# A change to a kernel

A Trainium2 kernel in raw Bass. Each change is traced through the code before it is run; then its result is given, and at the end why.

## The inputs

From the reference program:

~~~python
D_MODEL = 1024
BATCH = 1
SEQ = 256
DEPTH = 2
N_A_LAYERS = DEPTH // 2
N_B_LAYERS = DEPTH - N_A_LAYERS
Q_BLOCK = 128
NEG_INF = -1e30
NORM_EPS = 1e-6
NSA_HEADS = 16
NSA_GROUPS = 4
NSA_HPG = NSA_HEADS // NSA_GROUPS
NSA_DH = 64
CMP_BLOCK = 32
CMP_STRIDE = 16
CMP_HIDDEN = 256
SLC_BLOCK = 64
SLC_TOP = 16
WINDOW = 512
FORCE_SCORE = 1e4
NSA_IN_WIDTH = NSA_HEADS * NSA_DH + 6 * NSA_GROUPS * NSA_DH + 3 * NSA_HEADS
MLA_HEADS = 8
QK_NOPE = 128
QK_ROPE = 64
MLA_V = 128
Q_LORA = 384
KV_LORA = 256
ROPE_THETA = 10000.0
FFN_HIDDEN = -(-8 * D_MODEL // (3 * 256)) * 256
_gather_bg = jax.vmap(jax.vmap(lambda src, idx: src[idx]))
N_MIXERS = 2
D_FF = 2816
CONV_WIDTH = 31
N_HEADS = 8
HEAD_DIM = 64
QK_WIDTH = N_HEADS * 2 * HEAD_DIM
V_WIDTH = N_HEADS * 2 * HEAD_DIM
RMS_EPS = 1e-6
SUBLN_EPS = 1e-5
LN_EPS = 1e-5
N_CONV_LAYERS = (DEPTH + 1) // 2
N_ATTN_LAYERS = DEPTH // 2
_drawn_inputs = setup_inputs
def setup_inputs(seed=0):
    out = dict(first_inputs(seed))
    for name, value in second_inputs(seed + 1).items():
        if name != "x":
            out[name + "_2"] = value
    return out
def setup_inputs(seed=0):
    import zlib
    import numpy as np
    out = dict(_drawn_inputs(seed))
    spreads = {}
    factors = {'a_attn_norm': 3.271,
     'a_q_norm': 7.081,
     'a_kcmp_norm': 8.0,
     'a_kslc_norm': 8.0,
     'a_kwin_norm': 8.0,
     'a_cmp_pos_k': 8.0,
     'a_cmp_pos_v': 4.598,
     'a_cmp_k_b1': 8.0,
     'a_cmp_v_b1': 8.0,
     'kv_norm': 7.716,
     'kv_c_norm': 7.987,
     'kv_k_norm': 8.0,
     'b_attn_norm': 8.0,
     'b_q_a_norm': 8.0,
     'b_q_norm': 8.0,
     'conv_b_pw1_2': 21.299,
     'conv_ln_b_2': 22.686,
     'attn_lambda_q1_2': 30.94,
     'attn_subln_g_2': 21.968,
     'ffn_norm_pre_2': 6.706,
     'ffn_norm_post_2': 8.0,
     'mix_norm_pre_2': 4.996,
     'mix_norm_post_2': 6.871,
     'conv_b_dw_2': 8.0,
     'conv_ln_g_2': 8.0,
     'conv_b_pw2_2': 8.0,
     'attn_lambda_q2_2': 8.0,
     'attn_lambda_k2_2': 8.0}
    for name, (base, spread) in spreads.items():
        noise = np.random.default_rng([zlib.crc32(name.encode()), seed]).standard_normal(out[name].shape)
        drawn = base * np.exp(spread * noise) if base else spread * noise
        out[name] = jnp.asarray(drawn.astype(out[name].dtype))
    for name, factor in factors.items():
        out[name] = (out[name] * factor).astype(out[name].dtype)
    return out
~~~

## The kernel

This version passes the check below. Parts that the changes do not touch are left out, as marked.

~~~python
from contextlib import ExitStack
import numpy as np
import concourse.bass as bass
from concourse import mybir
ALU = mybir.AluOpType
ACT = mybir.ActivationFunctionType
F32 = mybir.dt.float32
F32R = mybir.dt.float32r
AX = mybir.AxisListType.X
P = 128
T = 256
NT = T // P
D = 1024
DC = D // P
EPS = 1e-6
LN_EPS = 1e-5
SUBLN_EPS = 1e-5
H1, G1, DH = 16, 4, 64
CMP_BLOCK, CMP_STRIDE, CMP_HIDDEN = 32, 16, 256
NCMP = (T - CMP_BLOCK) // CMP_STRIDE + 1
GJ = G1 * NCMP
IN_W = H1 * DH + 6 * G1 * DH + 3 * H1
COL_KC, COL_VC, COL_KS, COL_VS, COL_KW, COL_VW, COL_G = (H1 * DH + i * G1 * DH for i in range(7))
H2, NOPE, ROPE, VD = 8, 128, 64, 128
QL, KVL = 384, 256
QK = NOPE + ROPE
FF = 2816
# ... lines 28 to 38 stand in the diff
PITCH = UNIT // DC
U_IN, U_CMP, U_OUT, U_F1 = 0, 7, 10, 13
U_KVA, U_QA, U_KVB, U_QB, U_MO, U_F2 = 35, 36, 37, 39, 41, 44
U_F3, U_PW1, U_PW2, U_F4, U_F5 = 66, 88, 94, 97, 119
U_QKV, U_WO, U_F6, U_END = 141, 149, 152, 174
UNITS = U_END + 2
# ... lines 45 to 51 stand in the diff
    CO[_n] = _at
    _at += _w
NCOLS = _at
RO = {"kpe": 0, "qpe": 64, "lambda": 128}
NROWS = 128 + 4 * 64
KO, _at = {}, 0
for _n, _w in (("ident", 128), ("ones", 128), ("causal", 512), ("mask", 512), ("dist", 512),
# ... lines 59 to 90 left out
        before = max([last.get(b, -1) for row in banks for b in row])
# ... lines 92 to 107 left out
RSTD = {n: i for i, n in enumerate(
# ... lines 109 to 111 left out
NITEM = {"nsa": 2 * H1, "mla": H2, "diff": 2 * H3}
# ... lines 113 to 120 left out
FUNITS = [U_F1, U_F2, U_F3, U_F4, U_F5, U_F6]
POST_PIECES = [4, 3, 4, 4, 3, 4]
POST_BASE = [sum(POST_PIECES[:k]) for k in range(6)]
AFTER_POST = (5, 6, 7, 8, 9)
def item_blocks(kind, i):
    if kind == "nsa":
        return [(b, k) for b in range(2) for k in range(i % 2 + 1)]
# ... lines 128 to 134 stand in the diff
            return ctx.enter_context(nc.sbuf_tensor(name, shape, dt))
        def sem(name):
            return ctx.enter_context(nc.semaphore(name))
        raw = sb("raw", [P, 2, UNIT])
        whi = sb("whi", [P, 2, UNIT], F32R)
        wlo = sb("wlo", [P, 2, UNIT], F32R)
        x = sb("x", [P, NT, D])
        xn = sb("xn", [P, NT, D])
        hthi = sb("hthi", [P, DC, T], F32R)
        htlo = sb("htlo", [P, DC, T], F32R)
        proj = sb("proj", [P, 7168])
        tr = sb("tr", [P, 8192])
        att = sb("att", [P, 3072])
# ... lines 148 to 150 left out
        cols = sb("cols", [P, NCOLS])
# ... lines 152 to 168 left out
        bank = [ctx.enter_context(nc.psum_tensor(f"bank{i}", [P, 512], F32)) for i in range(8)]
        acc, tp, gub = bank[0:4], bank[4:6], bank[6:8]
        ident = const[:, KO["ident"]:KO["ident"] + P]
        ones = const[:, KO["ones"]:KO["ones"] + P]
        def col(name, i=0):
            return cols[:, CO[name] + i:CO[name] + i + 1]
        biasc = wide[:, :, :].rearrange("p a n -> p (a n)")[:, 0:NCONST - NKEEP]
        p1 = proj[:, 0:NT * IN_W].rearrange("p (t n) -> p t n", t=NT)
        kv = proj[:, 0:4096].rearrange("p (t h n) -> p t h n", t=NT, h=H2)
# ... lines 178 to 198 stand in the diff
        sq1 = att[:, 0:NT * 24 * 64].rearrange("p (t n) -> p t n", t=NT)
        blk = tr[:, 6144:6144 + 1920]
        kd = tr[:, 6144:8192].rearrange("p (t g d n) -> p t g d n", t=NT, g=8, d=2)
        pct = [xn[0:GJ, :, :].rearrange("p t n -> p (t n)").rearrange("p (h n) -> p h n", h=H1),
               tr[0:GJ, 6144:8192].rearrange("p (h n) -> p h n", h=H1)]
        kc2 = xn[:, :, :].rearrange("p t n -> p (t n)").rearrange("p (v a b n) -> p v a b n", v=2, a=2, b=2)
        hx = att[0:GJ, 1024:1536]
        sc_cmp = [att[:, 0:H1 * GJ], proj[:, NT * IN_W:NT * IN_W + H1 * GJ]]
        pr_cmp = [att[:, 1024:1024 + H1 * GJ], att[:, 2048:2048 + H1 * GJ]]
# ... lines 208 to 229 left out
        s_ldx, s_ldc, s_ldk, s_ldr = sem("x_loaded"), sem("cols_loaded"), sem("const_loaded"), sem("rows_loaded")
        s_ldi, s_ldbc = sem("identity_loaded"), sem("compressed_bias_loaded")
        s_lda = [sem("piece_a_loaded_0"), sem("piece_a_loaded_1")]
        s_ldb = [sem("piece_b_loaded_0"), sem("piece_b_loaded_1")]
        s_ldw = [sem("wide_loaded_0"), sem("wide_loaded_1")]
        s_hia, s_hib = sem("hi_a_done"), sem("hi_b_done")
        s_loa, s_lob = sem("lo_a_done"), sem("lo_b_done")
        s_usea, s_useb = sem("piece_a_used"), sem("piece_b_used")
        s_act, s_dve = sem("act_own"), sem("dve_own")
        s_x = sem("x_updated")
        s_std, s_rs = sem("std_done"), sem("rstd_done")
        s_gu, s_cgu = sem("gate_up_scaled"), sem("pw1_scaled")
        s_fin = sem("ffn_bank_finished")
        s_tr = sem("transposed")
        s_tf = [sem("transpose_bank_taken_0"), sem("transpose_bank_taken_1")]
        s_thi = sem("operand_hi_done")
        s_eva, s_evd = sem("step_taken_by_act"), sem("step_taken_by_dve")
        s_silu, s_hf, s_hh, s_hid = sem("silu_done"), sem("hidden_full"), sem("hidden_hi"), sem("hidden_done")
        s_fg = sem("gained_output_ready")
        s_half = sem("first_tile_done")
        s_sco, s_bia, s_exp, s_prob = sem("scores_done"), sem("scores_biased"), sem("exp_done"), sem("probs_done")
        s_pv = sem("values_summed")
        s_oh, s_ol, s_od = sem("output_hi_done"), sem("output_lo_done"), sem("output_taken")
# ... lines 253 to 265 stand in the diff
        block = ctx.enter_context(nc.Block())
        def pw1_ready(eng, u, m, c):
            if m == 0:
                eng.wait_ge(s_pw, sum(1 for w in PW1 for mm, q in enumerate(w) if mm == 0 and q % 2 and q <= 2 * c + 1))
            elif m == 1:
                eng.wait_ge(s_usea, u + 1)
            else:
                eng.wait_ge(s_useb, u + 1)
        @block.sync
        def _(sp):
            sp.dma_start(const[:, 0:P], const_d[:, 0:P]).then_inc(s_ldi, 16)
            sp.dma_start(x[:, :, :], x_d.rearrange("(t p) n -> p t n", p=P)).then_inc(s_ldx, 16)
            sp.dma_start(raw[:, 0, 0:UA], stream[0, :, 0:UA]).then_inc(s_lda[0], 16)
            sp.dma_start(cols[:, :], cols_d).then_inc(s_ldc, 16)
            sp.dma_start(raw[:, 0, UA:UNIT], stream[0, :, UA:UNIT]).then_inc(s_ldb[0], 16)
            sp.dma_start(raw[:, 1, 0:UA], stream[1, :, 0:UA]).then_inc(s_lda[1], 16)
            sp.dma_start(raw[:, 1, UA:UNIT], stream[1, :, UA:UNIT]).then_inc(s_ldb[1], 16)
            sp.dma_start(const[:, P:], const_d[:, P:NKEEP]).then_inc(s_ldk, 16)
            sp.dma_start(rows[:, :], rows_d[0].partition_broadcast(P)).then_inc(s_ldr, 16)
            sp.dma_start(biasc, const_d[:, NKEEP:NCONST]).then_inc(s_ldbc, 16)
            with sp.Fori(1, UNITS // 2) as i:
                for j in range(2):
                    sp.wait_ge(s_loa, i * 2 + (j - 1))
                    sp.dma_start(raw[:, j, 0:UA], stream[i * 2 + j, :, 0:UA]).then_inc(s_lda[j], 16)
                    sp.wait_ge(s_lob, i * 2 + (j - 1))
                    sp.dma_start(raw[:, j, UA:UNIT], stream[i * 2 + j, :, UA:UNIT]).then_inc(s_ldb[j], 16)
# ... lines 292 to 294 left out
            for j in range(2):
                sp.wait_ge(s_x, 4 * UPDATES - 2 + 2 * j)
                sl = slice(j * 512, (j + 1) * 512)
                sp.dma_start(out_d.rearrange("(t p) n -> p t n", p=P)[:, :, sl], x[:, :, sl]).then_inc(s_out, 16)
            sp.wait_ge(s_out, 32)
        @block.gpsimd
        def _(pool):
# ... lines 302 to 305 left out
            nc.gpsimd.memset(kcz[0:64, 1, :], 0.0)
            zero_halves().then_inc(ev["kz_zeroed"], 1)
            for n in range(7):
# ... lines 309 to 330 stand in the diff
                    k = {2: 0, 4: 1, 5: 2, 6: 3}[n]
                    pool.wait_ge(s_fg, POST_BASE[k] + POST_PIECES[k])
                if n == 4:
                    zero_halves().then_inc(ev["kz_zeroed"], 1)
                pool.dma_start(wide[:, n % 2, :], wide_d[n].partition_broadcast(P)).then_inc(s_ldw[n % 2], 16)
        @block.scalar
        def _(act):
            n = dict(own=0, thi=0)
            def own(ins):
                n["own"] += 1
                ins.then_inc(s_act, 1)
                act.wait_ge(s_act, n["own"])
# ... lines 343 to 348 left out
            def hi_b(u, i=0):
                s = u % 2
                act.wait_ge(s_ldb[s], i * 16 + 16 * (u // 2 + 1))
                if u >= 2:
                    act.wait_ge(s_useb, i * 2 + (u - 1))
                nc.scalar.activation(whi[:, s, UA:UNIT], raw[:, s, UA:UNIT], ACT.Copy).then_inc(s_hib, 1)
            def step(u, dst=None, m=None, first=False):
# ... lines 356 to 359 left out
                if dst is not None:
                    banks = plan[u][0]
                    act.wait_ge(s_useb, u + 1)
                    if m is not None:
                        act.wait_ge(s_rs, RSTD[f"n{m}"] + 1)
# ... lines 365 to 368 left out
            def evict(u, dst, m):
                banks = plan[u][0]
                act.wait_ge(s_useb, u + 1)
                act.wait_ge(s_rs, RSTD[f"n{m}"] + 1)
# ... lines 373 to 377 left out
            def sqrt(name, cnt, dim, eps, at=0):
                if RSTD[name] >= 1:
                    act.wait_ge(s_rs, RSTD[name])
                r = vcmp.shape[0] if name == "kcmp" else P
                nc.scalar.activation(std[0:r, at:at + cnt], ss[0:r, at:at + cnt], ACT.Sqrt,
                                     scale=1.0 / dim, bias=eps).then_inc(s_std, 1)
# ... lines 384 to 392 left out
            def operand(name, chunks, free, after_first=None, out=hthi):
                if free:
                    act.wait_ge(s_useb, free)
# ... lines 396 to 419 left out
            def post_ffn(k, f):
                sqrt_table()
                for n_, q in enumerate((0, 2, 1, 3)):
                    if n_ < 3:
                        act.wait_ge(s_fin, 3 * FUNITS.index(f) + n_ + 1)
                    else:
                        act.wait_ge(s_useb, f + FC)
# ... lines 427 to 430 left out
            def mixer_out(first):
                for w in range(3):
# ... lines 433 to 440 left out
                    for t in range(NT):
                        at = 8 + 3 * t + w
# ... lines 443 to 448 left out
            def attention(kind):
                base, cnt = ITEM0[kind], NITEM[kind]
                def post(i):
# ... lines 452 to 458 left out
                    if kind == "diff":
                        act.wait_ge(s_pv, g + 1)
                        nc.scalar.activation(diff_o[:, i % 2, (i // 2) * P:(i // 2 + 1) * P], gub[g % 2][:, 0:P], ACT.Copy)
                        at = (i % 2) * H3 + i // 2
# ... lines 463 to 466 left out
                for i in range(cnt + LAG):
# ... lines 468 to 470 left out
                    if i < cnt:
# ... lines 472 to 474 left out
                        for b in range(2):
                            ins = nc.scalar.activation(s_pr[:, g % 2, b, 0:nk], s_sc[:, g % 2, b, 0:nk], ACT.Exp,
                                                       bias=nmax[:, g % 2, b:b + 1],
# ... lines 478 to 521 left out
            for q in range(4):
                ins = nc.scalar.activation(att[:, q * GJ:(q + 1) * GJ], tp[r % 2][:, q * GJ:(q + 1) * GJ], ACT.Identity,
                                           bias=col("b1", q))
# ... lines 525 to 607 left out
            def q_squares(u):
                act.wait_ge(s_eva, plan[u][2])
                act.wait_ge(s_evd, plan[u][3])
                for t in range(NT):
                    for h in range(4 * (u - U_QB), 4 * (u - U_QB) + 4):
                        at = 6144 + (4 * t + h % 4) * QK
# ... lines 614 to 636 left out
            for r in range(4):
                rr = RD["k2"] + r
                act.wait_ge(s_tr, rr + 1)
                nc.scalar.activation(kT2[:, 2 * r:2 * r + 2, :], tp[rr % 2][:, :].rearrange("p (a n) -> p a n", a=2),
                                     ACT.Copy, scale=col("knope")).then_inc(s_tf[rr % 2], 1)
# ... lines 642 to 651 left out
            hi_a(U_F2 + 1)
            operand("op_f2", [(c, col("ffn_norm", 8 + c)) for c in range(DC)], U_F2)
            ffn(1, 3)
            hi_a(U_F3 + 1)
            operand("op_f3", [(c, col("ffn_pre", c)) for c in range(DC)], U_F3)
# ... lines 657 to 662 stand in the diff
                hi_a(u + 1)
                if w == 0:
                    norm(5)
                for q in chunks:
                    if q % 2:
                        c = q // 2
# ... lines 669 to 685 stand in the diff
                act.wait_ge(ev["lny_ready"], q + 1)
                for c in (2 * q, 2 * q + 1):
                    ins = nc.scalar.activation(conv_s[:, c, :], conv_c[:, c, :], ACT.Silu, scale=col("ln_g", c),
                                               bias=col("ln_b", c))
                own(ins)
                h = slice(2 * q, 2 * q + 2)
                nc.scalar.activation(hthi[:, h, :], conv_s[:, h, :], ACT.Copy).then_inc(ev["conv_hi"], 1)
# ... lines 693 to 728 left out
        def _(pe):
# ... lines 730 to 747 left out
            def operand_ahead(name, src, there):
# ... lines 749 to 751 left out
                def ready(k):
# ... lines 753 to 767 left out
            def norm_rows(name, m):
                r = RD[name]
                pe.wait_ge(s_rs, RSTD[f"n{m}"] + 1)
# ... lines 771 to 775 left out
            def taken(name, cnt):
                last = RD[name] + cnt - 1
                for r in (last - 1, last):
                    pe.wait_ge(s_tf[r % 2], r // 2 + 1)
            def step(u, k0=0, ready=None):
# ... lines 781 to 803 left out
                ins.then_inc(s_useb, 1)
            def step_by_tile(u, hi, lo, k0):
# ... lines 806 to 809 left out
                for t in range(NT):
# ... lines 811 to 824 left out
                    ins.then_inc(s_useb if t else s_half, 1)
            def gate_up_first(f, ready):
                s = f % 2
                pe.wait_ge(s_loa, f + 1)
                for k in range(DC):
                    ready(k)
                    for half in range(2):
                        out, at = gub[0][:, half * T:(half + 1) * T], half * 1024 + k * P
                        nc.tensor.matmul(out, whi[:, s, at:at + P], hthi[:, k, :], start=k == half == 0, stop=False,
                                         skip_group_check=True)
                        nc.tensor.matmul(out, whi[:, s, at:at + P], htlo[:, k, :], start=False, stop=False,
                                         skip_group_check=True)
                        ins = nc.tensor.matmul(out, wlo[:, s, at:at + P], hthi[:, k, :], start=False, stop=k == DC - 1,
                                               skip_group_check=True)
                ins.then_inc(s_usea, 1)
            def gate_up(f, c, i=0, halfway=None):
                s, b = (f + c) % 2, c % 2
                pe.wait_ge(s_loa, i * 2 + (f + c + 1))
                for half in range(2):
                    for k in range(DC):
                        if halfway is not None and half == 0 and k == DC // 2:
                            halfway()
                        at = half * 1024 + k * P
# ... lines 848 to 850 left out
            def down(f, fi, c, i=0, start=False, stop=False):
# ... lines 852 to 854 left out
                for j in range(2):
                    for t in range(NT):
                        lhs, sl = slice(t * P, (t + 1) * P), slice(UA + j * 512, UA + (j + 1) * 512)
                        nc.tensor.matmul(acc[2 * t + j][:, :], hidhi[:, b, lhs], whi[:, s, sl], start=start, stop=False,
                                         skip_group_check=True)
                        nc.tensor.matmul(acc[2 * t + j][:, :], hidhi[:, b, lhs], wlo[:, s, sl], start=False, stop=False,
                                         skip_group_check=True)
# ... lines 862 to 877 left out
            def down_prev(f, fi, i):
# ... lines 879 to 881 left out
                for t in range(NT):
                    for j in range(2):
                        lhs, sl = slice(t * P, (t + 1) * P), slice(UA + j * 512, UA + (j + 1) * 512)
                        for a, w in ((hidhi, whi), (hidhi, wlo), (hidlo, whi)):
                            ins = nc.tensor.matmul(acc[2 * t + j][:, :], a[:, 1, lhs], w[:, s, sl], start=False, stop=False,
                                                   skip_group_check=True)
                ins.then_inc(s_useb, 1)
            def attention(kind):
                base, cnt = ITEM0[kind], NITEM[kind]
# ... lines 891 to 960 left out
            pe.wait_ge(s_ldi, 16)
# ... lines 962 to 972 left out
            for w in range(3):
                u = U_CMP + w
                s = u % 2
                for m in range(12 if w < 2 else 8):
# ... lines 977 to 985 left out
                    at = slice(m * CMP_HIDDEN, (m + 1) * CMP_HIDDEN)
                    ins = mm3(acc[2 + v][0:GJ, 0:CMP_HIDDEN], blkhi[:, mv], blklo[:, mv], whi[:, s, at], wlo[:, s, at],
                              e % 16 == 0, e % 16 == 15)
                    if e == 30:
                        ins.then_inc(s_useb, 1)
                    if m == 7:
                        ins.then_inc(s_usea, 1)
                if w < 2:
                    ins.then_inc(s_useb, 1)
# ... lines 995 to 1009 left out
            for t in range(NT):
                for c in range(H1 // 2):
                    at = (c % 4) * 2 * GJ
# ... lines 1013 to 1052 left out
            pe.wait_ge(ev["qpe_ready"], 1)
            rounds("qpe", 2, P, lambda q: [(P, P, qpe[:, t, 2 * c:2 * c + 2, :].rearrange("p a n -> p (a n)"))
                                           for c in (2 * q, 2 * q + 1) for t in range(NT)])
            taken("qpe", 2)
            attention("mla")
            pe.wait_ge(s_ol, 16)
            for u in range(U_MO, U_MO + 3):
# ... lines 1060 to 1065 stand in the diff
                s = u % 2
                pe.wait_ge(s_loa, u + 1)
                for m, q in enumerate(chunks):
                    if m == 2:
# ... lines 1070 to 1072 left out
                    for k in range(DC):
                        if q == 0:
                            ready(k)
                        at = m * 1024 + k * P
                        ins = mm3(gub[(q // 2) % 2][:, (q % 2) * T:(q % 2 + 1) * T], whi[:, s, at:at + P],
                                  wlo[:, s, at:at + P], hthi[:, k, :], htlo[:, k, :], k == 0, k == DC - 1)
                        if len(chunks) == 2 and m == 1 and k == 0:
                            pe.wait_ge(s_lob, u + 1)
                            ins.then_inc(s_useb, 1)
                    if m == 0 and q % 2:
                        ins.then_inc(s_pw, 1)
                    if m == 1:
                        ins.then_inc(s_usea, 1)
                    if m == 2:
# ... lines 1087 to 1119 stand in the diff
                step(u)
            ffn(3, 6)
            ffn(4, 7)
            step(U_QKV, ready=x_operand("op_qkv", 8))
            for u in range(U_QKV + 1, U_QKV + 8):
                step(u)
                if u - U_QKV in QK3:
                    name, first = QK3[u - U_QKV]
                    at = 0 if name == "q3" else 1024
# ... lines 1129 to 1141 left out
        def _(dve):
            n = dict(own=0)
            V = nc.vector
            def own(ins):
                n["own"] += 1
                ins.then_inc(s_dve, 1)
                dve.wait_ge(s_dve, n["own"])
# ... lines 1149 to 1158 left out
            def step(u, dst=None, m=None, first=False, between=None):
# ... lines 1160 to 1165 left out
                dve.wait_ge(s_useb, u + 1)
                if dst is not None:
                    evict(u, dst, m)
            def evict(u, dst, m=None):
                banks = plan[u][0]
                dve.wait_ge(s_useb, u + 1)
# ... lines 1172 to 1189 left out
            def rstd(name, cnt, r=P, at=0):
                dve.wait_ge(s_std, RSTD[name] + 1)
                V.reciprocal(rs[0:r, at:at + cnt], std[0:r, at:at + cnt]).then_inc(s_rs, 1)
                dve.wait_ge(s_rs, RSTD[name] + 1)
# ... lines 1194 to 1196 left out
            def copied_rows(name):
                r = RD[name]
                dve.wait_ge(s_tr, r + 1)
                V.tensor_copy(rb[:, :], tp[r % 2][:, 0:T]).then_inc(s_tf[r % 2], 1)
# ... lines 1201 to 1213 left out
            def ffn(fi, m):
                f = FUNITS[fi]
                def chunk(j, i=0, first=False):
# ... lines 1217 to 1228 left out
                    dve.wait_ge(s_useb, i * 2 + (f + j - 1))
# ... lines 1230 to 1238 left out
            def add_ffn(f):
                for j in range(2):
                    for t in range(NT):
                        if j + t < 2:
                            dve.wait_ge(s_fin, 3 * FUNITS.index(f) + 2 * j + t + 1)
                        else:
                            dve.wait_ge(s_useb, f + FC)
                        sl = slice(j * 512, (j + 1) * 512)
                        V.tensor_tensor(x[:, t, sl], x[:, t, sl], acc[2 * t + j][:, :], ALU.add).then_inc(s_x, 1)
            def post_ffn(k, row):
# ... lines 1249 to 1259 left out
                V.tensor_tensor(ss[:, 0:2], ss[:, 8:12].rearrange("p (t j) -> p t j", j=2)[:, :, 0],
                                ss[:, 8:12].rearrange("p (t j) -> p t j", j=2)[:, :, 1], ALU.add).then_inc(s_phs, 1)
# ... lines 1262 to 1267 left out
                for j in range(2):
                    for t in range(NT):
                        add_scaled(t, slice(j * 512, (j + 1) * 512)).then_inc(s_x, 1)
# ... lines 1271 to 1311 left out
            def attention(kind):
                base, cnt = ITEM0[kind], NITEM[kind]
                def bias(i):
# ... lines 1315 to 1321 left out
                    if kind == "mla":
                        mask = const[:, KO["mask"]:KO["mask"] + 512].rearrange("p (t n) -> p t n", t=2)
                        for b in range(2):
                            at = 16 + 8 * b + i
# ... lines 1326 to 1374 left out
            def blocks():
                dve.wait_ge(s_tf[(RD["kcvc"] + 1) % 2], (RD["kcvc"] + 1) // 2 + 1)
                for v in range(2):
                    for half in range(2):
                        src = kc2[:, v, :, :, :].rearrange("p a b n -> p (a b) n").rearrange("p g (j c r) -> p g j c r", c=8, r=2)
                        src = src[:, :, half:half + NCMP, :, 0].rearrange("p g j c -> p c g j")
                        at = (v * 16 + half * 8) * GJ
# ... lines 1382 to 1422 left out
            for r in range(4):
                rr = RD["q1"] + r
                dve.wait_ge(s_tr, rr + 1)
                V.tensor_scalar(qT[:, 2 * r:2 * r + 2, :], tp[rr % 2][:, :].rearrange("p (a n) -> p a n", a=2),
                                col("q_norm"), DH ** -0.5, ALU.mult, ALU.mult).then_inc(s_tf[rr % 2], 1)
            dve.wait_ge(ev["gelu_sig"], 1)
            V.tensor_tensor(att[:, 720:960], att[:, 480:720], att[:, 0:240], ALU.mult).then_inc(ev["gelu_ready"], 1)
# ... lines 1430 to 1555 left out
            rope(1).then_inc(ev["qpe_ready"], 1)
            lo_a(U_MO)
            for r in range(4):
                rr = RD["q2"] + r
                dve.wait_ge(s_tr, rr + 1)
                V.tensor_scalar(qT[:, 2 * r:2 * r + 2, :], tp[rr % 2][:, :].rearrange("p (a n) -> p a n", a=2),
                                col("qnope"), None, ALU.mult).then_inc(s_tf[rr % 2], 1)
# ... lines 1563 to 1568 left out
            own(V.tensor_scalar(rs[:, 16:32], rs[:, 16:32], float(QK) ** -0.5, None, ALU.mult))
            attention("mla")
            add_steps(U_MO)
            operand("op_f2", [(c, col("ffn_norm", 8 + c)) for c in range(DC)])
            ffn(1, 3)
            add_ffn(U_F2)
            operand("op_f3", [(c, col("ffn_pre", c)) for c in range(DC)])
            ffn(2, 4)
            post_ffn(0, 0)
# ... lines 1578 to 1596 stand in the diff
                lo_a(u + 1)
                if w == 0:
                    norm_rows("r_conv", 5)
                for m, q in enumerate(chunks):
                    if q % 2:
                        c = q // 2
# ... lines 1603 to 1628 stand in the diff
                    V.tensor_tensor(conv_c[:, h, :], conv_c[:, h, :], conv_r[:, 1, :].unsqueeze(1).to_broadcast([P, 2, T]),
                                    ALU.mult).then_inc(ev["lny_ready"], 1)
                if q >= 1:
                    h = slice(2 * q - 2, 2 * q)
                    dve.wait_ge(ev["conv_hi"], q)
                    V.tensor_tensor(htlo[:, h, :], conv_s[:, h, :], hthi[:, h, :].bitcast(F32), ALU.subtract)\
# ... lines 1635 to 1646 left out
            V.tensor_reduce(lam[:, 0:2], lamt[:, :].rearrange("p (a n) -> p a n", a=2), AX, ALU.add).then_inc(ev["lam_sum"], 1)
# ... lines 1648 to 1660 left out
            V.tensor_scalar(sgain[:, :], col("subln"), 1.0 - LAMBDA_INIT, None, ALU.mult)
# ... lines 1662 to 1680 left out
def lay_stream(a):
    s = np.zeros((UNITS, P, UNIT), np.float32)
    def projection(u0, w, width=PITCH):
        for i in range(-(-w.shape[1] // width)):
            part = w[:, i * width:(i + 1) * width]
# ... lines 1686 to 1697 left out
    for i in range(3):
        part = w1[:, i * UNIT:(i + 1) * UNIT]
# ... lines 1700 to 1719 left out
def lay_cols(a):
    def v(x):
        return x.reshape(-1, P).T
    def twice(x):
        return np.concatenate([x, x])[:, None]
    parts = {
# ... lines 1726 to 1728 left out
        "kslc_norm": twice(a["a_kslc_norm"][0]), "kwin_norm": twice(a["a_kwin_norm"][0]),
        "b1": np.concatenate([v(a["a_cmp_k_b1"]), v(a["a_cmp_v_b1"])], 1),
        "pos": np.concatenate([v(a["a_cmp_pos_k"]), v(a["a_cmp_pos_v"])], 1),
        "w2": np.concatenate([chunks(a["a_cmp_k_w2"][0]).reshape(P, -1), chunks(a["a_cmp_v_w2"][0]).reshape(P, -1)], 1),
# ... lines 1733 to 1739 stand in the diff
    return np.concatenate([a["kv_k_norm"][NOPE:], a["b_q_norm"][0, NOPE:], a["attn_lambda_q1_2"][0], a["attn_lambda_k1_2"][0],
                           a["attn_lambda_q2_2"][0], a["attn_lambda_k2_2"][0]])[None]
# ... lines 1742 to 1747 stand in the diff
    allowed = key[None, :] <= tok[:, None]
    dist = (key[None, :] - tok[:, None]).astype(f)
    def tiles(m):
        return m.reshape(NT, P, -1).transpose(1, 0, 2).reshape(P, -1).astype(f)
    j = np.arange(NCMP)
    end, mid = j * CMP_STRIDE + CMP_BLOCK - 1, (j * CMP_STRIDE).astype(f) + f(0.5 * (CMP_BLOCK - 1))
    biasc = np.full((T, H1, G1, NCMP), f(-1e30))
# ... lines 1755 to 1759 left out
    parts = {
# ... lines 1761 to 1763 left out
        "valid": tiles((tok >= CMP_BLOCK - 1).astype(f)[:, None]), "cos": tiles(np.cos(ang)), "sin": tiles(np.sin(ang)),
    }
    out = np.zeros((P, NCONST), f)
    for name, m in parts.items():
        out[:, KO[name]:KO[name] + m.shape[1]] = m
    return out
def kernel(**inputs):
    import concourse.bacc as bacc
    from concourse.bass_utils import run_bass_kernel_spmd
# ... lines 1773 to 1778 stand in the diff
    args = [nc.dram_tensor(k, v.shape, mybir.dt.from_np(v.dtype), kind="ExternalInput").ap() for k, v in arrays.items()]
    args.append(nc.dram_tensor("out_0", (T, D), F32, kind="ExternalOutput").ap())
    build(nc, *args)
    r = run_bass_kernel_spmd(nc, [arrays], core_ids=[0])
    return r.results[0]["out_0"].reshape(1, T, D)
~~~

## The check

Each version is built for the chip and then run in the instruction-level simulator with its race detector on. The run must end, and the outputs must be finite and agree with the reference within bounds. A version can fail by a data race, a semaphore race, a deadlock, NaN or inf, wrong values, a read of memory that it has not written, or a refusal by the build. The simulator fills memory that was never written with NaN and refuses most reads of bytes that still belong to an earlier tile.

## Change 1, to the kernel above

~~~diff
--- before.py
+++ after.py
@@ -28,11 +28,12 @@
 FC = FF // P
 TAPS = 31
 PAD = (TAPS - 1) // 2
-CONV_DVE = 5
-CONV_PE = D // P - CONV_DVE
-SHARED = CONV_DVE - 1
-SPLIT = 15
-EARLY = 2
+STACK = 4
+GROUP = P // STACK
+SHIFTS = -(-TAPS // STACK)
+UPITCH = 288
+SLOTS = 4
+BEHIND = 2
 H3 = 8
 LAMBDA_INIT = 0.8 - 0.6 * float(np.exp(-0.3))
 UNIT, UA = 3072, 2048
@@ -45,7 +46,7 @@
 COLS = [("attn_norm", 8), ("kv_norm", 8), ("b_attn_norm", 8), ("ffn_norm", 16), ("ffn_pre", 32),
         ("mix_pre", 16), ("q_norm", 1), ("kcmp_norm", 1), ("kslc_norm", 1), ("kwin_norm", 1),
         ("b1", 4), ("pos", 32), ("w2", 256), ("kv_c_norm", 2), ("q_a_norm", 3), ("knope", 1),
-        ("qnope", 1), ("b_pw1", 16), ("ln_g", 8), ("ln_b", 8), ("b_dw", 8), ("w_dw", TAPS * 8),
+        ("qnope", 1), ("b_pw1", 16), ("ln_g", 8), ("ln_b", 8), ("b_dw", 8),
         ("subln", 1)]
 CO, _at = {}, 0
 for _n, _w in COLS:
@@ -128,7 +129,7 @@
     if kind == "mla":
         return [(0, 0), (1, 0), (1, 1)]
     return [(0, 0), (0, 1)]
-def build(nc, stream, cols_d, rows_d, wide_d, x_d, const_d, out_d):
+def build(nc, stream, cols_d, rows_d, wide_d, taps_d, x_d, const_d, out_d):
     ctx = ExitStack()
     with ctx:
         def sb(name, shape, dt=F32):
@@ -178,21 +179,18 @@
         q2 = proj[:, 4096:7168].rearrange("p (t h n) -> p t h n", t=NT, h=H2)
         p3 = proj[:, 0:6144].rearrange("p (t n) -> p t n", t=NT)
         m_out = proj[:, 0:NT * D].rearrange("p (t n) -> p t n", t=NT)
-        conv_u = proj[:, 0:8 * (T + 2 * PAD)].rearrange("p (c n) -> p c n", c=8)
+        conv_u = proj[:, 0:8 * UPITCH].rearrange("p (c n) -> p c n", c=8)
         conv_c = proj[:, 2304:4352].rearrange("p (c n) -> p c n", c=8)
         conv_s = proj[:, 4352:6400].rearrange("p (c n) -> p c n", c=8)
         conv_r = proj[:, 6400:6912].rearrange("p (c n) -> p c n", c=2)
-        diag = [v.rearrange("p (k n) -> p k n", n=P) for v in (tr[:, 2048:8192], att[:, :], proj[:, 3584:6400])]
-        diag_runs, left = [], [v.shape[1] for v in diag]
-        for c in range(CONV_DVE, 8):
-            k = 0
-            while k < TAPS:
-                part = [room > 0 for room in left].index(True)
-                cnt = min(TAPS - k, left[part])
-                diag_runs.append((c, k, cnt, part, diag[part].shape[1] - left[part]))
-                left[part] -= cnt
-                k += cnt
-        diag_shared = xn[:, :, :].rearrange("p t n -> p (t n)").rearrange("p (k n) -> p k n", n=P)
+        tap_w = [(tr[:, 2048 + 1024 * c:3072 + 1024 * c] if c < 6 else att[:, 1024 * (c - 6):1024 * (c - 5)])
+                 .rearrange("p (g q n) -> p g q n", g=STACK, q=SHIFTS) for c in range(8)]
+        spare = [v[:, at:at + UPITCH] for v, room in ((xn[:, :, :].rearrange("p t n -> p (t n)"), 2048),
+                                                      (att[:, 2048:3072], 1024), (proj[:, 4352:6400], 2048))
+                 for at in range(0, room - UPITCH + 1, UPITCH)]
+        stacked = [spare[STACK * i:STACK * (i + 1)] for i in range(SLOTS)]
+        conv_bank = [acc[c // 2][:, (c % 2) * T:(c % 2 + 1) * T] for c in range(8)]
+        mean_bank, var_bank = tp[0][:, 0:T], tp[1][:, 0:T]
         diff_o = proj[:, 0:NT * D].rearrange("p (t n) -> p t n", t=NT)
         qT = tr[:, 0:2048].rearrange("p (c n) -> p c n", c=8)
         kz = tr[:, 2048:6144].rearrange("p (m g n) -> p m g n", m=2, g=8)
@@ -253,13 +251,15 @@
         s_pss, s_phs = sem("post_square_summed"), sem("post_halves_added")
         s_pw, s_sig, s_glu = sem("pw1_gate_done"), sem("sigmoid_done"), sem("glu_done")
         s_out = sem("stored")
+        s_tap = sem("tap_weights_loaded")
+        s_stk = [sem(f"stacked_{i}") for i in range(SLOTS)]
+        s_dw, s_cc = sem("chunk_convolved"), sem("chunk_biased")
         ev = {name: sem(name) for name in (
             "blk_ready", "sq1_ready", "ss1_ready", "qn_ready", "kd_ready",
             "hx_ready", "gelu_in", "gelu_sig", "gelu_ready", "w2_done", "kcd_ready",
             "gates_ready", "cs0", "cs1", "cm0", "cm1", "ce0", "ce1", "cp0", "cp1", "kz_zeroed",
             "ckv_ready", "qa_ready", "k2_sq", "k2_ss", "q2_sq", "q2_ss", "k2n_ready", "q2n_ready", "kpe_ready",
-            "diagonals_ready", "conv_summed", "conv_early", "sum_ready",
-            "qpe_ready", "conv_ready", "mean_done", "centred", "sq_ready", "var_done",
+            "qpe_ready", "mean_done", "centred", "sq_ready", "var_done",
             "conv_std", "lny_ready", "conv_hi", "conv_lo",
             "lam_sum", "lam_exp", "sub_ready")}
         plan = projection_plan()
@@ -309,22 +309,11 @@
                 if n == 0:
                     pool.wait_ge(ev["cm1"], 1)
                 if n == 2:
-                    pool.wait_ge(s_ldi, 16)
-                    pool.wait_ge(s_ldc, 16)
                     pool.wait_ge(s_ol, 16)
                     pool.wait_ge(s_x, 12)
-                    dw = cols[:, CO["w_dw"]:CO["w_dw"] + 8 * TAPS].rearrange("p (k c) -> p c k", c=8)
-                    for c, k, cnt, part, at in diag_runs:
-                        ins = nc.gpsimd.tensor_tensor(
-                            diag[part][:, at:at + cnt, :], ident.unsqueeze(1).to_broadcast([P, cnt, P]),
-                            dw[:, c, k:k + cnt].unsqueeze(2).to_broadcast([P, cnt, P]), ALU.mult)
-                    ins.then_inc(ev["diagonals_ready"], 1)
-                    pool.wait_ge(s_rs, RSTD["n5"] + 1)
-                    cnt = TAPS - SPLIT
-                    nc.gpsimd.tensor_tensor(
-                        diag_shared[:, 0:cnt, :], ident.unsqueeze(1).to_broadcast([P, cnt, P]),
-                        dw[:, SHARED, SPLIT:TAPS].unsqueeze(2).to_broadcast([P, cnt, P]), ALU.mult)\
-                        .then_inc(ev["diagonals_ready"], 1)
+                    for c in range(8):
+                        pool.wait_ge(s_useb, U_F2 + 2 + 2 * c)
+                        pool.dma_start(tap_w[c].rearrange("p g q n -> p (g q n)"), taps_d[c]).then_inc(s_tap, 16)
                 if n == 3:
                     pool.wait_ge(s_evd, plan[U_PW2 + 2][3])
                 elif n >= 2:
@@ -657,6 +646,18 @@
             ffn(2, 4)
             post_ffn(0, U_F3)
             operand("op_conv", [(c, col("mix_pre", c)) for c in range(DC)], U_PW1)
+            def stack(c):
+                act.wait_ge(s_glu, c + 1)
+                if c >= SLOTS:
+                    act.wait_ge(s_dw, c - SLOTS + 1)
+                for g in range(STACK):
+                    for j in range(STACK):
+                        act.dma_start(stacked[c % SLOTS][g][j * GROUP:(j + 1) * GROUP, 0:UPITCH - STACK],
+                                      conv_u[g * GROUP:(g + 1) * GROUP, c, j:j + UPITCH - STACK])\
+                            .then_inc(s_stk[c % SLOTS], 16)
+            def biased(c):
+                act.wait_ge(s_dw, c + 1)
+                nc.scalar.activation(conv_c[:, c, :], conv_bank[c], ACT.Identity, bias=col("b_dw", c)).then_inc(s_cc, 1)
             for w, chunks in enumerate(PW1):
                 u = U_PW1 + w
                 hi_b(u)
@@ -669,17 +670,17 @@
                         act.wait_ge(s_cgu, c + 1)
                         nc.scalar.activation(sg[:, c % 2, :], gu[:, c % 2, T:2 * T], ACT.Sigmoid,
                                              bias=col("b_pw1", 8 + c)).then_inc(s_sig, 1)
-            act.wait_ge(ev["conv_summed"], 1)
-            for c in range(CONV_PE):
-                ins = nc.scalar.activation(conv_c[:, CONV_DVE + c, :], acc[2 + c // 2][:, (c % 2) * T:(c % 2 + 1) * T],
-                                           ACT.Identity, bias=col("b_dw", CONV_DVE + c))
-            ins.then_inc(ev["sum_ready"], 1)
-            for q in range(2):
+                        stack(c)
+                        if c > BEHIND:
+                            biased(c - BEHIND - 1)
+            for c in range(7 - BEHIND, 8):
+                biased(c)
+            for q in range(4):
                 act.wait_ge(ev["centred"], q + 1)
-                h = slice(4 * q, 4 * q + 4)
+                h = slice(2 * q, 2 * q + 2)
                 nc.scalar.activation(conv_s[:, h, :], conv_c[:, h, :], ACT.Square).then_inc(ev["sq_ready"], 1)
             act.wait_ge(ev["var_done"], 1)
-            nc.scalar.activation(conv_r[:, 0, :], acc[1][:, 0:T], ACT.Sqrt, bias=LN_EPS)\
+            nc.scalar.activation(conv_r[:, 0, :], var_bank, ACT.Sqrt, bias=LN_EPS)\
                 .then_inc(ev["conv_std"], 1)
             act.wait_ge(s_useb, U_PW2)
             for q in range(4):
@@ -1060,6 +1061,20 @@
                 step(u)
             ffn(1, 3)
             ffn(2, 4)
+            def convolve(c):
+                pe.wait_ge(s_tap, 16 * 8)
+                pe.wait_ge(s_stk[c % SLOTS], 16 * STACK * STACK * (c // SLOTS + 1))
+                for q in range(SHIFTS):
+                    for g in range(STACK):
+                        ins = nc.tensor.matmul(conv_bank[c][g * GROUP:(g + 1) * GROUP, :], tap_w[c][:, g, q, :],
+                                               stacked[c % SLOTS][g][:, STACK * q:STACK * q + T],
+                                               start=q == 0, stop=q == SHIFTS - 1, skip_group_check=True)
+                ins.then_inc(s_dw, 1)
+            def mean_of(chunks_):
+                for c in chunks_:
+                    pe.wait_ge(s_cc, c + 1)
+                    ins = nc.tensor.matmul(mean_bank, ones, conv_c[:, c, :], start=c == 0, stop=c == 7)
+                return ins
             ready = x_operand("op_conv", 5)
             for w, chunks in enumerate(PW1):
                 u = U_PW1 + w
@@ -1087,33 +1102,17 @@
                         ins.then_inc(s_useb, 1)
                     if q == 2:
                         norm_rows("r_conv", 5)
-            pe.wait_ge(ev["diagonals_ready"], 1)
-            pe.wait_ge(s_glu, 8)
-            for c, k0, cnt, part, at in diag_runs:
-                b = c - CONV_DVE
-                for k in range(k0, k0 + cnt):
-                    ins = nc.tensor.matmul(acc[2 + b // 2][:, (b % 2) * T:(b % 2 + 1) * T], diag[part][:, at + k - k0, :],
-                                           conv_u[:, c, k:k + T], start=k == 0, stop=k == TAPS - 1)
-            ins.then_inc(ev["conv_summed"], 1)
-            pe.wait_ge(ev["diagonals_ready"], 2)
-            for k in range(SPLIT, TAPS):
-                ins = nc.tensor.matmul(acc[1][:, 0:T], diag_shared[:, k - SPLIT, :], conv_u[:, SHARED, k:k + T],
-                                       start=k == SPLIT, stop=k == TAPS - 1)
-            ins.then_inc(ev["conv_summed"], 1)
-            pe.wait_ge(ev["conv_early"], 1)
-            for c in (0, 1):
-                nc.tensor.matmul(acc[0][:, 0:T], ones, conv_c[:, c, :], start=c == 0, stop=False)
-            pe.wait_ge(ev["sum_ready"], 1)
-            for c in range(CONV_DVE, 8):
-                nc.tensor.matmul(acc[0][:, 0:T], ones, conv_c[:, c, :], start=False, stop=False)
-            pe.wait_ge(ev["conv_ready"], 1)
-            for c in range(2, CONV_DVE):
-                ins = nc.tensor.matmul(acc[0][:, 0:T], ones, conv_c[:, c, :], start=False, stop=c == CONV_DVE - 1)
-            ins.then_inc(ev["mean_done"], 1)
+                    if q % 2 and q // 2 >= BEHIND:
+                        convolve(q // 2 - BEHIND)
+            taken("r_conv", 1)
+            mean_of(range(0, 8 - BEHIND - 1))
+            for c in range(8 - BEHIND, 8):
+                convolve(c)
+            mean_of(range(8 - BEHIND - 1, 8)).then_inc(ev["mean_done"], 1)
             for c in range(8):
-                if c % 4 == 0:
-                    pe.wait_ge(ev["sq_ready"], c // 4 + 1)
-                ins = nc.tensor.matmul(acc[1][:, 0:T], ones, conv_s[:, c, :], start=c == 0, stop=c == 7)
+                if c % 2 == 0:
+                    pe.wait_ge(ev["sq_ready"], c // 2 + 1)
+                ins = nc.tensor.matmul(var_bank, ones, conv_s[:, c, :], start=c == 0, stop=c == 7)
             ins.then_inc(ev["var_done"], 1)
             step(U_PW2, ready=lambda k: pe.wait_ge(ev["conv_lo"], k // 2 + 1) if k % 2 == 0 else None)
             for u in range(U_PW2 + 1, U_PW2 + 3):
@@ -1578,19 +1577,6 @@
             operand("op_conv", [(c, col("mix_pre", c)) for c in range(DC)], lambda: add_second_half(0))
             V.memset(conv_u[:, :, 0:PAD], 0.0)
             V.memset(conv_u[:, :, PAD + T:], 0.0)
-            def conv_taps(chunks_, k0, k1, ready=None):
-                for k in range(k0, k1):
-                    for c in chunks_:
-                        w = col("w_dw", k * 8 + c)
-                        if k == 0:
-                            ins = V.tensor_scalar(conv_c[:, c, :], conv_u[:, c, 0:T], w, col("b_dw", c), ALU.mult, ALU.add)
-                        else:
-                            ins = V.scalar_tensor_tensor(out=conv_c[:, c, :], in0=conv_u[:, c, k:k + T], scalar=w,
-                                                         in1=conv_c[:, c, :], op0=ALU.mult, op1=ALU.add)
-                    if k < k1 - 1 or ready is None:
-                        own(ins)
-                if ready is not None:
-                    ins.then_inc(ready, 1)
             for w, chunks in enumerate(PW1):
                 u = U_PW1 + w
                 lo_b(u)
@@ -1603,26 +1589,17 @@
                         pw1_ready(dve, u, m, c)
                         V.tensor_tensor(gu[:, c % 2, :].rearrange("p (h n) -> p h n", h=2), gate_up_bank[c % 2], both, ALU.mult)\
                             .then_inc(s_cgu, 1)
-                        if 2 <= c < 7:
-                            dve.wait_ge(s_glu, 2)
-                            conv_taps((0, 1), EARLY * (c - 2), EARLY * (c - 1))
                         dve.wait_ge(s_sig, c + 1)
                         V.scalar_tensor_tensor(out=conv_u[:, c, PAD:PAD + T], in0=gu[:, c % 2, 0:T], scalar=col("b_pw1", c),
                                                in1=sg[:, c % 2, :], op0=ALU.add, op1=ALU.mult).then_inc(s_glu, 1)
-            dve.wait_ge(s_glu, 8)
-            conv_taps((0, 1), 5 * EARLY, TAPS, ready=ev["conv_early"])
-            conv_taps(range(2, CONV_DVE), 0, SPLIT)
-            conv_taps(range(2, SHARED), SPLIT, TAPS)
-            dve.wait_ge(ev["conv_summed"], 2)
-            V.tensor_tensor(conv_c[:, SHARED, :], conv_c[:, SHARED, :], acc[1][:, 0:T], ALU.add).then_inc(ev["conv_ready"], 1)
             dve.wait_ge(ev["mean_done"], 1)
-            mean = acc[0][:, 0:T].unsqueeze(1).to_broadcast([P, 4, T])
-            for q in range(2):
-                h = slice(4 * q, 4 * q + 4)
+            mean = mean_bank.unsqueeze(1).to_broadcast([P, 2, T])
+            for q in range(4):
+                h = slice(2 * q, 2 * q + 2)
                 V.tensor_tensor(conv_c[:, h, :], conv_c[:, h, :], mean, ALU.subtract).then_inc(ev["centred"], 1)
             dve.wait_ge(ev["conv_std"], 1)
             own(V.reciprocal(conv_r[:, 1, :], conv_r[:, 0, :]))
-            dve.wait_ge(ev["centred"], 2)
+            dve.wait_ge(ev["centred"], 4)
             for q in range(5):
                 if q < 4:
                     h = slice(2 * q, 2 * q + 2)
@@ -1733,7 +1710,7 @@
         "kv_c_norm": v(a["kv_c_norm"]), "q_a_norm": v(a["b_q_a_norm"]),
         "knope": a["kv_k_norm"][:NOPE, None], "qnope": a["b_q_norm"][0, :NOPE, None],
         "b_pw1": v(a["conv_b_pw1_2"]), "ln_g": v(a["conv_ln_g_2"]), "ln_b": v(a["conv_ln_b_2"]),
-        "b_dw": v(a["conv_b_dw_2"]), "w_dw": v(a["conv_w_dw_2"]), "subln": v(a["attn_subln_g_2"]),
+        "b_dw": v(a["conv_b_dw_2"]), "subln": v(a["attn_subln_g_2"]),
     }
     return np.ascontiguousarray(np.concatenate([parts[n] for n, _ in COLS], 1))
 def lay_rows(a):
@@ -1742,6 +1719,13 @@
 def lay_wide(a):
     post, mix = a["ffn_norm_post_2"], a["mix_norm_post_2"]
     return np.stack([post[0, 0], a["conv_b_pw2_2"][0], mix[0], post[0, 1], post[1, 0], mix[1], post[1, 1]])
+def lay_taps(a):
+    w = np.zeros((SHIFTS * STACK, 8, STACK, GROUP), np.float32)
+    w[0:TAPS] = a["conv_w_dw_2"].reshape(TAPS, 8, STACK, GROUP)
+    out = np.zeros((8, STACK, GROUP, STACK, SHIFTS, GROUP), np.float32)
+    n = np.arange(GROUP)
+    out[:, :, n, :, :, n] = w.reshape(SHIFTS, STACK, 8, STACK, GROUP).transpose(4, 2, 1, 3, 0)
+    return out.reshape(8, P, STACK * SHIFTS * GROUP)
 def shape_constants():
     f = np.float32
     tok, key = np.arange(T), np.arange(T)
@@ -1773,6 +1757,7 @@
     a = {k: np.asarray(v) for k, v in inputs.items()}
     arrays = {
         "in_stream": lay_stream(a), "in_cols": lay_cols(a), "in_rows": lay_rows(a), "in_wide": lay_wide(a),
+        "in_taps": lay_taps(a),
         "in_x": np.ascontiguousarray(a["x"][0]), "in_const": shape_constants(),
     }
     nc = bacc.Bacc("TRN2", target_bir_lowering=False, num_devices=1)
~~~

### Trace

1. The diff, hunk by hunk.
- Constants: STACK=4, GROUP=32, SHIFTS=ceil(31/4)=8, UPITCH=288, SLOTS=4, BEHIND=2.
- COLS and lay_cols lose `w_dw`; `build` gains `taps_d`.
- Views: conv_u pitch becomes 288. `tap_w`, `spare` and `stacked` lie in tr, att, xn and proj. `conv_bank` puts two chunks in each of acc[0..3]; mean is in tp[0] and var in tp[1].
- Semaphores: s_tap, s_stk[0..3], s_dw and s_cc are added; five events are removed.
- Pool: eight tap DMAs replace the diagonal builds.
- ACT: `stack(c)` issues 16 DMAs and `biased(c)` evicts conv_bank[c]. Squares go in four pairs.
- PE: `convolve(c)` and `mean_of`; var goes to tp[1].
- DVE: the tap arithmetic is removed; centring goes in four pairs.
- Host: `lay_taps` and the `in_taps` array.

2. Do the views fit and stay apart? conv_u takes proj 0:2304, and conv_c starts at 2304. tap_w c=0..5 takes tr 2048:8192; c=6,7 takes att 0:2048. The spares are 7 in xn (0..1728), 3 in att 2048:2912 and 7 in proj from 4352, so 17, and 16 are used. Slot 0 is xn 0-3. Slot 1 is xn 4-6 and att 0. Slot 2 is att 1-2 and proj 0-1. Slot 3 is proj 2-5, ending at 4352+6*288=6080. None meets conv_u, conv_c or tap_w. The overlap with conv_s matters only at the ACT Square, which follows `mean_done`, issued after convolve(7). This closes.

3. Is every byte read also written? A DMA reads conv_u columns j:j+284, at most 3:287. The memsets write 0:15 and 271:288, and the GLU writes 15:271. The matmul reads stacked columns 4q:4q+256, at most 28:284, and 0:284 is written. The quadrant pieces j=0..3 cover all 128 partitions. `act.wait_ge(s_glu, c + 1)` precedes the DMAs, and DVE's strict FIFO places the memsets before that increment. This closes.

4. Does the stacked algebra give the convolution? stacked[g][32j+n, t] = u[32g+n, t+j]. At shift q the matmul adds weight[(j,n), g, q, n'] times u at t+4q+j, so the weight must be w[4q+j] where n=n'. In `out[:, :, n, :, :, n]` the two advanced indices are separated by slices, so the result shape is (n, c, j, g, q). `w.reshape(SHIFTS, STACK, 8, STACK, GROUP).transpose(4, 2, 1, 3, 0)` has axes (q,j,c,g,n) turned into (n,c,j,g,q). These match, and tap 31 is zero. The argument order stream, cols, rows, wide, taps, x, const matches `build`. Values close.

5. Are the new operands legal? Each matmul has K=128, M=32, N=256 in fp32, with output partitions 32g:32g+32. The Trainium skill's TensorE page allows column tiles starting at 0/32/64/96. The SBUF-to-SBUF DMAs are plain, with partition in dim 0, and ACT may issue them. The taps DMA is [128,1024] on both sides.

6. Do the accumulation flags damage a neighbour? For c=0 the order is q outer, g inner, with `start=q == 0`. Each start clears one bank × one quadrant, and the four g values use four quadrants. Chunk 1 starts in acc[0] columns 256:512 after chunk 0 has stopped; only bits are cleared, so chunk 0's data stays. The mean group in tp[0] stays open during convolve(6) and convolve(7), which write acc[3]. This closes.

7. Semaphore counts. One stack adds 16*16=256 to its slot. PE waits for 256 for c=0..3 and 512 for c=4..7. stack(4) is issued only after `act.wait_ge(s_dw, c - SLOTS + 1)`, that is s_dw>=1, which PE reaches after its wait for 256. No later DMA can fill an earlier count. s_tap waits for the full 128.

8. Is there a cycle? convolve(0) follows q=5, convolve(1) q=7 and convolve(5) q=15. At c=4 ACT waits for s_dw>=1, then `biased(1)` waits for s_dw>=2, met by PE after q=7. At c=7, stack waits for s_dw>=4 and biased(4) waits for s_dw>=5, met after q=13. At the tail, mean_of(0..4) needs s_cc=5, already given by biased(4); then convolve(6), convolve(7) and biased(5..7) follow. Every wait points backwards, so there is no deadlock.

9. Old contents of xn, tr and att. Slot 0's DMA follows s_glu>=1, which comes behind DVE `norm_rows("r_conv", 5)`, behind PE's wait on the n5 reciprocal, behind ACT's square root. The tap DMAs keep `s_ol` 16 and `s_x` 12, the guards of the old diagonals over the same tr and att ranges, and add s_useb 46..60. For tp, `taken("r_conv", 1)` waits for both parities. After the mean and var reads, PE's next tp use lies behind `conv_lo`, which needs both.

10. Who keeps ACT off a bank that PE writes? conv_bank[0] and conv_bank[1] are both acc[0], at columns 0:256 and 256:512, on all four quadrants. ACT's biased(0) has `act.wait_ge(s_dw, c + 1)`, so s_dw>=1. It is issued at c=3, after `s_glu` 4 and stack(3). PE's convolve(1) is issued after q=7, with only `pe.wait_ge(s_tap, 16 * 8)` and `pe.wait_ge(s_stk[c % SLOTS], ...)` for slot 1 at 256. Does either wait order it after biased(0)? Slot 1 was filled by stack(1), two chunks before biased(0). Does biased(0) wait for convolve(1)? It needs s_dw 1, not 2. So nothing orders the pair.

11. Does timing tend to separate them? After q=7, PE goes straight into convolve(1): 32 fp32 matmuls of 256 columns, several microseconds. In that time DVE scales, ACT applies the sigmoid, DVE writes conv_u, and ACT issues 16 DMAs and reads acc[0]. The read falls in or near the middle of the matmuls. The same pattern repeats with biased(2) against convolve(3) in acc[1], biased(4) against convolve(5) in acc[2], and biased(6) against convolve(7) in acc[3]. For the last pair PE goes from convolve(6) directly to convolve(7), while ACT needs only s_dw 7 and its short earlier evictions. Bytes are disjoint, but the Trainium skill's PSUM page says a TensorE write and a ScalarE access in one bank × quadrant collide even at disjoint columns, and that guarding must go by bank × quadrant. Step 6 settled only the bits, not this.

12. Later accesses: step(U_PW2) writes acc after every biased (s_cc 8 before the mean). DVE reads tp[0] while var is written to tp[1], a different bank. `centred` 4 matches four increments.

13. Weighing. Addresses, values, counts and progress all close. The remaining fault is the unordered pair convolve(c+1) and biased(c) for even c, met first at acc[0]. It should be reported as a PSUM bank conflict. The doubt is that the bytes are disjoint, so a detector that compares only bytes would let the version through.

Verdict before the run: it fails with a data race (chance of passing: 45 in 100).

### Result

The version failed with a data race.

~~~text
PsumBankConflict: PSUM bank conflict (core 0): Activation READ(bank0) and the earlier PE WRITE(bank0) both use PSUM bank 0, partitions 0-31, and nothing orders them: the earlier instruction is PE instruction #5792 and engine Activation is only synchronized with PE instructions through #5763.
Prior Instruction I-4985 :  PE Matmult out=[dt.float32@bank0_set+256:[[512, 32], [1, 256]]] in=[dt.float32@xn_set+1180:[[2048, 128], [1, 256]], dt.float32@tr_set+3296:[[8192, 128], [1, 32]]] start_tensor_calc=False stop_tensor_calc=True tile_size=(128, 32) tile_position=(0, 0) 
Current Instruction I-1177 : ACT Activation wait:S[chunk_convolved]>=1 out=[dt.float32@proj_set+2304:[[7168, 128], [1, 256]]] in=[dt.float32@bank0_set:[[512, 128], [1, 256]], dt.float32@cols_set+423:[[432, 128], [1, 1]], 1, 0] func=ActivationFunctionType.Identity  update:S[chunk_biased]++1
~~~

## Trying a fix

Step 10 found this: PE #5792 writes bank0 columns from 256, convolve(1), while Activation, waiting `chunk_convolved` >= 1, reads bank0 as biased(0), synchronized only through #5763. Chunks four apart should share a bank, and `convolve` must wait for the earlier chunk's `s_cc`, on all four banks.

~~~diff
--- before.py
+++ after.py
@@ -190,5 +190,5 @@
                  for at in range(0, room - UPITCH + 1, UPITCH)]
         stacked = [spare[STACK * i:STACK * (i + 1)] for i in range(SLOTS)]
-        conv_bank = [acc[c // 2][:, (c % 2) * T:(c % 2 + 1) * T] for c in range(8)]
+        conv_bank = [acc[c % 4][:, (c // 4) * T:(c // 4 + 1) * T] for c in range(8)]
         mean_bank, var_bank = tp[0][:, 0:T], tp[1][:, 0:T]
         diff_o = proj[:, 0:NT * D].rearrange("p (t n) -> p t n", t=NT)
@@ -1064,4 +1064,6 @@
             def convolve(c):
                 pe.wait_ge(s_tap, 16 * 8)
+                if c >= 4:
+                    pe.wait_ge(s_cc, c - 3)
                 pe.wait_ge(s_stk[c % SLOTS], 16 * STACK * STACK * (c // SLOTS + 1))
                 for q in range(SHIFTS):
~~~

Chunks 0 to 3 now have a bank each, and convolve(4) to convolve(7) wait for biased(0) to biased(3). ACT issues biased(0) at chunk 3, while convolve(4) follows q=13, so the counts 1 to 4 close no cycle. Banks acc[1] to acc[3] are entered earlier than before, but still after the n5 reciprocal. The main risk is a second fault in left-out lines or in the new DMAs. Chance of passing: 80 in 100.

The patched version passed the check.

The run confirms that the remap and the `s_cc` wait together clear the conflict; neither was run alone, and the patched version was not run on a chip. The patch cures the fault: neighbouring chunks use different banks, and a shared bank is rewritten only after its eviction. It gives up no part of the change. By the printed code the remap does the work: for c >= 4, convolve(c) already waits for stack(c), which follows the sigmoid of chunk c, and ScalarE's strict FIFO puts that sigmoid behind biased(c - 4). The `s_cc` wait only states this order directly. The printed code shows no other place to mend.

## Why change 1 failed

The deciding rule comes from the Trainium skill's PSUM page: accesses by two engines to one bank × quadrant must be ordered even where their columns are disjoint.

Before the change, ACT read acc[2] and acc[3] only after `conv_summed`, which PE raised behind the last matmul of `diag_runs`; PE then went on in acc[1]. By the same page an overlapping TensorE write and ScalarE read raises `PSUM_COLLISION` and mostly returns wrong data, so a chip would be harmed when the two overlap (not run).

The trace in hindsight. The verdict was right, though the chance of passing was put as high as 45. Step 10 decided it by listing both sides' waits; step 11 supplied the bank × quadrant rule. The doubt in step 13, that a detector might compare bytes only, is settled: the check objects at disjoint columns. The duration in step 11, "several microseconds", and where the read falls within it are estimates; no run shows the duration. Step 9's account of xn's earlier readers rests partly on left-out lines; the patched version keeps those views and waits and passes. The trace named no second fault, and the runs showed none.

To carry over. When a batch of PSUM results evicted at the end becomes a chunk-by-chunk pipeline, list for each bank × quadrant which chunk the reader takes while PE writes the next, and require that the two be ordered, directly or through other waits, wherever they share one, even at disjoint columns.
